# A change to a kernel

A Trainium2 kernel in Tile. Each change is traced through the code before it is run; then its result is given, and at the end why.

## The inputs

From the reference program:

~~~python
D_MODEL = 1024
BATCH = 1
SEQ = 1024
DEPTH = 1
CHUNK = 64
EPS = 1e-6
GDN_HEADS = 4
GDN_DK = 128
GDN_DV = 128
GDN_CONV = 4
ATT_HEADS = 8
ATT_DH = 64
ATT_BAND = 9
REL_CLIP = 128
D_FF = 2816
FFN_CONV = 3
KEY_A = GDN_HEADS * GDN_DK
VAL_A = GDN_HEADS * GDN_DV
WIDTH_B = ATT_HEADS * ATT_DH
IN_SIZES = (KEY_A, KEY_A, VAL_A, VAL_A, GDN_HEADS, GDN_HEADS,
            WIDTH_B, WIDTH_B, WIDTH_B, D_MODEL, D_MODEL)
IN_SPLITS = tuple(sum(IN_SIZES[:i + 1]) for i in range(len(IN_SIZES) - 1))
D_IN = sum(IN_SIZES)
CONV_A = 2 * KEY_A + VAL_A
kernel_name = "hybrid_gdn_bandattn_convffn"
_drawn_inputs = setup_inputs
def setup_inputs(seed: int = 0) -> dict:
    key = jax.random.key(seed)
    ks = jax.random.split(key, 20)
    f32 = jnp.float32
    nrm = lambda k, shape, s: jax.random.normal(k, shape, f32) * s
    gain = lambda k, shape: 1.0 + 0.02 * jax.random.normal(k, shape, f32)
    dt = jnp.exp(jax.random.uniform(ks[4], (DEPTH, GDN_HEADS), f32, np.log(1e-3), np.log(1e-1)))
    return {
        "x": nrm(ks[0], (BATCH, SEQ, D_MODEL), 1.0),
        "norm_mix_w": gain(ks[1], (DEPTH, D_MODEL)),
        "w_in": nrm(ks[2], (DEPTH, D_MODEL, D_IN), D_MODEL ** -0.5),
        "conv_qkv_w": nrm(ks[3], (DEPTH, GDN_CONV, CONV_A), GDN_CONV ** -0.5),
        "a_log": jnp.log(jax.random.uniform(ks[5], (DEPTH, GDN_HEADS), f32, 1.0, 16.0)),
        "dt_bias": dt + jnp.log(-jnp.expm1(-dt)),
        "gdn_norm_w": gain(ks[6], (DEPTH, GDN_DV)),
        "w_branch_a": nrm(ks[7], (DEPTH, VAL_A, D_MODEL), VAL_A ** -0.5),
        "w_branch_b": nrm(ks[8], (DEPTH, WIDTH_B, D_MODEL), WIDTH_B ** -0.5),
        "rel_bias": nrm(ks[9], (DEPTH, ATT_HEADS, 2 * REL_CLIP + 1), 0.5),
        "w_out": nrm(ks[10], (DEPTH, D_MODEL, D_MODEL), D_MODEL ** -0.5),
        "norm_ffn_w": gain(ks[11], (DEPTH, D_MODEL)),
        "w_up": nrm(ks[12], (DEPTH, D_MODEL, 2 * D_FF), D_MODEL ** -0.5),
        "conv_ffn_w": nrm(ks[13], (DEPTH, FFN_CONV, 2 * D_FF), FFN_CONV ** -0.5),
        "conv_ffn_b": nrm(ks[14], (DEPTH, 2 * D_FF), 0.02),
        "w_down": nrm(ks[15], (DEPTH, D_FF, D_MODEL), D_FF ** -0.5),
        "norm_final_w": gain(ks[16], (D_MODEL,)),
    }
def setup_inputs(seed=0):
    import zlib
    import numpy as np
    out = dict(_drawn_inputs(seed))
    spreads = {}
    factors = {'norm_mix_w': 4.481,
     'gdn_norm_w': 7.719,
     'norm_ffn_w': 13.458,
     'conv_ffn_b': 13.927,
     'norm_final_w': 8.202,
     'rel_bias': 3.069}
    for name, (base, spread) in spreads.items():
        noise = np.random.default_rng([zlib.crc32(name.encode()), seed]).standard_normal(out[name].shape)
        drawn = base * np.exp(spread * noise) if base else spread * noise
        out[name] = __import__('jax').numpy.asarray(drawn.astype(out[name].dtype))
    for name, factor in factors.items():
        out[name] = (out[name] * factor).astype(out[name].dtype)
    return out
~~~

## The kernel

This version passes the check below. Parts that the changes do not touch are left out, as marked.

~~~python
import itertools
import concourse.bass as bass
import concourse.tile as tile
from concourse import bass_utils, mybir
from concourse._compat import with_exitstack
from contextlib import ExitStack
F32 = mybir.dt.float32
F32R = mybir.dt.float32r
AF = mybir.ActivationFunctionType
ALU = mybir.AluOpType
AX = mybir.AxisListType
PSUM = bass.MemoryType.PSUM
DRAM = bass.MemoryType.DRAM
P = 128
D = 1024
KT = D // P
T = 1024
NT = T // P
HN = 512
CH = 64
GH = 4
AH = 8
FF = 2816
FT = FF // P
EPS = 1e-6
NEG = -1.0e30
GFILL = (1, 3, 4, 1, 0)
AFILL = (0, 0, 0)
AHEAD = 2
LEAD = 1
PRI = 4000
BAND = 640
@with_exitstack
def hybrid_kernel(ctx: ExitStack, tc: tile.TileContext, a, dbg=None):
    nc = tc.nc
    mm = nc.tensor.matmul
    dbg = dbg or {}
    def dump(name, ap):
        if name in dbg:
            nc.sync.dma_start(dbg[name], ap)
    cst = ctx.enter_context(tc.tile_pool(name="cst", bufs=1))
    wst = ctx.enter_context(tc.tile_pool(name="wst", bufs=2))
    big = ctx.enter_context(tc.tile_pool(name="big", bufs=1))
    sml = ctx.enter_context(tc.tile_pool(name="sml", bufs=8))
    stg = ctx.enter_context(tc.tile_pool(name="stg", bufs=2))
    dp = ctx.enter_context(tc.tile_pool(name="dp", bufs=1, space=DRAM))
    BH = big.tile([P, KT, T], F32R, name="BH")
    BL = big.tile([P, KT, T], F32R, name="BL")
    ident = cst.tile([P, P], F32, name="ident")
    mhalf = cst.tile([P, 16], F32, name="mhalf")
    nc.vector.memset(mhalf, -0.5)
    ones = cst.tile([P, 1], F32, name="ones")
    nc.vector.memset(ones, 1.0)
    def rsqrt(out, in_):
        n = in_.shape[-1]
        nc.gpsimd.tensor_tensor(out=out, in0=in_, in1=mhalf[:, 0:n], op=ALU.pow)
    def split(src, hi, lo, eng=None):
        nc.scalar.copy(hi, src)
        (eng or nc.gpsimd).tensor_tensor(out=lo, in0=src, in1=hi.bitcast(F32), op=ALU.subtract)
    def load_w(src):
        nk = src.shape[1]
        raw = wst.tile([P, nk, P], F32, tag="raw", name="wraw")
        nc.sync.dma_start(raw, src)
        hi = wst.tile([P, nk, P], F32R, tag="hi", name="whi")
        lo = wst.tile([P, nk, P], F32R, tag="lo", name="wlo")
        split(raw, hi, lo)
        return hi, lo
    def proj(pool, w, xh, xl, nk, halves=False):
        wh, wl = w
        ps = pool.tile([P, T], F32, tag="mm", name="psproj")
# ... lines 71 to 84 left out
    def proj_half(w, xh, xl, nk, e):
        wh, wl = w
        ps = psP.tile([P, HN], F32, tag="p", name="psph")
        s = slice(e * HN, (e + 1) * HN)
        for k in range(nk):
            mm(ps, wh[:, k, :], xh[:, k, s], start=k == 0, stop=False)
            mm(ps, wh[:, k, :], xl[:, k, s], start=False, stop=False)
            mm(ps, wl[:, k, :], xh[:, k, s], start=False, stop=k == nk - 1)
        return ps, s
    def norm_tile(t, xt, wb, pool, psum, tag):
        junk = pool.tile([P, D], F32, tag="nh", name="junk")
        ssq = sml.tile([P, 1], F32, tag="ssq", name="ssq")
        nc.scalar.activation(junk, xt, AF.Square, accum_out=ssq)
        ms = sml.tile([P, 1], F32, tag="ms", name="ms")
        nc.vector.tensor_scalar(out=ms, in0=ssq, scalar1=1.0 / D, scalar2=EPS, op0=ALU.mult, op1=ALU.add)
        rs = sml.tile([P, 1], F32, tag="rs", name="rs")
        rsqrt(rs, ms)
        ht = pool.tile([P, D], F32, tag="nh", name="ht")
        nc.vector.scalar_tensor_tensor(out=ht, in0=xt, scalar=rs, in1=wb, op0=ALU.mult, op1=ALU.mult)
        s = slice(t * P, (t + 1) * P)
        for e in range(2):
            ps = psum.tile([P, HN], F32, tag=tag, name="pst")
            for i in range(4):
                k = 4 * e + i
                nc.tensor.transpose(out=ps[:, i * P:(i + 1) * P], in_=ht[:, k * P:(k + 1) * P], identity=ident)
            pv = ps.rearrange("p (k t) -> p k t", t=P)
            ks = slice(4 * e, 4 * e + 4)
            nc.scalar.copy(BH[:, ks, s], pv)
            nc.vector.tensor_tensor(out=BL[:, ks, s], in0=pv, in1=BH.bitcast(F32)[:, ks, s], op=ALU.subtract)
    psx = ExitStack()
    psP = psx.enter_context(tc.tile_pool(name="psP", bufs=2, space=PSUM))
    psy = ExitStack()
    psa = psy.enter_context(tc.tile_pool(name="psa", bufs=3, space=PSUM))
    psc = psy.enter_context(tc.tile_pool(name="psc", bufs=3, space=PSUM))
    dO = dp.tile([GH, P, T], F32, name="dO")
    dG = dp.tile([2 * KT, P, T], F32, name="dG")
    def gate_steps(n):
        for _ in range(n):
            i = next(gates, None)
            if i is not None:
                yield from gate(i)
    def gate(i):
        w = load_w(a["w_tiles"][4 * GH + 12 + i])
        gt = stg.tile([P, T], F32, tag="gt", name="gt")
        for e in range(2):
            ps, s = proj_half(w, BH, BL, KT, e)
            nc.scalar.activation(gt[:, s], ps, AF.Tanh, scale=0.5)
            if e == 0:
                yield
        nc.sync.dma_start(dG[i], gt)
        yield
    gates = iter(range(2 * KT))
    def gate_fill(n):
        for _ in gate_steps(n):
            pass
    def weave(main, fill, n_main, n_fill, lead=0):
        done = 0
        for i, _ in enumerate(main):
            while done * n_main < (i + 1 + lead) * n_fill:
                next(fill, None)
                done += 1
        for _ in fill:
            pass
    gx = ExitStack()
    gw = gx.enter_context(tc.tile_pool(name="gw", bufs=1, reuse_waits="tile"))
    gp = gx.enter_context(tc.tile_pool(name="gp", bufs=1, reuse_waits="tile"))
    gc = gx.enter_context(tc.tile_pool(name="gc", bufs=1, reuse_waits="tile"))
    gd = gx.enter_context(tc.tile_pool(name="gd", bufs=2, space=DRAM))
    ones2 = gc.tile([P, P], F32, name="ones2")
    nc.vector.memset(ones2, 1.0)
    prm = gc.tile([P, 129], F32, name="prm")
    nc.sync.dma_start(prm, a["prm"])
    nw = prm[:, 49:57]
    ws = []
    def first_norm(e):
        s = slice(e * HN, (e + 1) * HN)
        rb = psa.tile([P, HN], F32, tag="a", name="rb")
        for i in range(4):
            xt = gp.tile([P, D], F32, tag=("Kd", "U")[i % 2], name="xt", bufs=2)
            nc.sync.dma_start(xt, a["x"][(4 * e + i) * P:(4 * e + i + 1) * P, :])
            if e == 0 and i == 0:
                nc.sync.dma_start(ident, a["consts"][:, 0:P])
            ssq = sml.tile([P, 1], F32, tag="ssq", name="ssq")
            nc.scalar.activation(xt, xt, AF.Square, accum_out=ssq)
            ms = sml.tile([P, 1], F32, tag="ms", name="ms")
            nc.vector.tensor_scalar(out=ms, in0=ssq, scalar1=1.0 / D, scalar2=EPS, op0=ALU.mult, op1=ALU.add)
            rs = sml.tile([P, 1], F32, tag="rs", name="rs")
            rsqrt(rs, ms)
            dg = gp.tile([P, P], F32, tag=("Zt", "tmp", "Z11", "B1")[i], name="dg")
            nc.vector.tensor_scalar_mul(dg, ident, rs)
            mm(rb[:, i * P:(i + 1) * P], ones2, dg, start=True, stop=True)
        if e == 0:
            ws.append(load_w(a["w_tiles"][GH]))
        for q in range(2):
            xT = gp.tile([P, 4, HN], F32, tag="WQ", name="xT", bufs=3)
            for j2 in range(2):
                k2 = 2 * q + j2
                nc.sync.dma_start(xT[:, 2 * j2:2 * j2 + 2, :],
                                  a["xT"][k2 * 256:(k2 + 1) * 256, s].rearrange("(k p) t -> p k t", p=P))
            for j in range(4):
                k = 4 * q + j
                hf = gp.tile([P, HN], F32, tag=("decb", "decT", "mb", "nL")[j], name="hf")
                nc.vector.scalar_tensor_tensor(out=hf, in0=xT[:, j, :], scalar=nw[:, k:k + 1], in1=rb,
                                               op0=ALU.mult, op1=ALU.mult)
                split(hf, BH[:, k, s], BL[:, k, s], nc.vector if j % 2 else nc.gpsimd)
    first_norm(0)
    ws.append(load_w(a["w_tiles"][0]))
    wba = prm[:, 65:129].rearrange("p (k c) -> p k c", c=8)
    wba2 = gc.tile([P, KT, 32], F32R, name="wba2")
    nc.vector.memset(wba2.bitcast(F32), 0.0)
    nc.vector.tensor_copy(wba2[:, :, 0:8], wba)
    nc.vector.tensor_tensor(out=wba2[:, :, 8:16], in0=wba, in1=wba2.bitcast(F32)[:, :, 0:8], op=ALU.subtract)
    cw = prm[:, 0:48].rearrange("p (t j) -> p t j", j=4)
    nc.vector.tensor_scalar_mul(prm[:, 0:49], prm[:, 0:49], 0.5)
    gnw = prm[:, 48:49]
# ... lines 200 to 203 left out
    first_norm(1)
    wraw, whi, wlo = (gw.tile([P, KT, P], dt, tag=tg, name="wv") for dt, tg in ((F32, "sq"), (F32R, "nKs"), (F32R, "Vs")))
    nc.sync.dma_start(wraw, a["w_tiles"][2 * GH])
    split(wraw, whi, wlo)
    ws.append((whi, wlo))
    cm = gc.tile([P, 1024], F32, name="cm")
    nc.sync.dma_start(cm, a["consts"][:, P:P + 1024])
    mle, mle_sw, mgt = cm[:, 0:128], cm[:, 128:256], cm[:, 256:384]
    chA, chB = cm[:, 384:512], cm[:, 512:640]
    mle64, mgt64 = cm[:, 640:704], cm[:, 704:768]
    E8 = cm[:, 768:1024].rearrange("p (a c) -> p a c", c=32)
    baf = gp.tile([P, T], F32, tag="zs", name="baf")
    def ba_half(e):
        s = slice(e * HN, (e + 1) * HN)
        psb = psP.tile([P, HN], F32, tag="p", name="psba")
        for k in range(KT):
            mm(psb[0:32], wba2[:, k, :], BH[:, k, s], start=k == 0, stop=False)
            mm(psb[0:32], wba2[:, k, :], BL[:, k, s], start=False, stop=k == KT - 1)
        nc.scalar.copy(baf[0:32, s], psb[0:32])
    fold = gc.tile([32, 8], F32, name="fold")
    nc.sync.dma_start(fold, a["fold"])
    def decays():
        psg = psa.tile([P, HN], F32, tag="a", name="psbat")
        for p in range(NT):
            mm(psg[:, p * 8:(p + 1) * 8], baf[0:32, p * P:(p + 1) * P], fold, start=True, stop=True)
        bav = psg[:, 0:64].rearrange("p (n c) -> p n c", c=8)
        beta = gc.tile([P, NT, GH], F32, name="beta")
        nc.scalar.activation(beta, bav[:, :, 0:GH], AF.Exp, scale=-1.0)
        nc.vector.tensor_scalar_add(beta, beta, 1.0)
        nc.vector.reciprocal(beta, beta)
        tt = gc.tile([P, NT, GH], F32, name="tt")
        nc.vector.tensor_tensor(out=tt, in0=bav[:, :, GH:8], in1=dtb.unsqueeze(1).broadcast_to([P, NT, GH]), op=ALU.add)
        mx = gc.tile([P, NT, GH], F32, name="mx")
        nc.vector.tensor_scalar_max(mx, tt, 0.0)
        na = gc.tile([P, NT, GH], F32, name="na")
        nc.vector.scalar_tensor_tensor(out=na, in0=mx, scalar=-2.0, in1=tt, op0=ALU.mult, op1=ALU.add)
        y = gc.tile([P, NT, GH], F32, name="y")
        nc.scalar.activation(y, na, AF.Exp)
        u1 = gc.tile([P, NT, GH], F32, name="u1")
        nc.vector.tensor_scalar_add(u1, y, 1.0)
        lnu = gc.tile([P, NT, GH], F32, name="lnu")
        nc.scalar.activation(lnu, u1, AF.Ln)
        dl = gc.tile([P, NT, GH], F32, name="dl")
        nc.vector.scalar_tensor_tensor(out=dl, in0=u1, scalar=-1.0, in1=y, op0=ALU.add, op1=ALU.subtract)
        ru = gc.tile([P, NT, GH], F32, name="ru")
        nc.vector.reciprocal(ru, u1)
        nc.vector.tensor_mul(dl, dl, ru)
        nc.vector.tensor_sub(lnu, lnu, dl)
        nc.vector.tensor_add(lnu, lnu, mx)
        g = gc.tile([P, NT, GH], F32, name="g")
        nc.vector.tensor_tensor(out=g, in0=lnu, in1=nea.unsqueeze(1).broadcast_to([P, NT, GH]), op=ALU.mult)
        ghi = gc.tile([P, NT, GH], F32R, name="ghi")
        glo = gc.tile([P, NT, GH], F32R, name="glo")
        split(g, ghi, glo)
        mleR = gc.tile([P, P], F32R, name="mleR")
        nc.scalar.copy(mleR, mle)
        mgtR = gc.tile([P, P], F32R, name="mgtR")
        nc.scalar.copy(mgtR, mgt)
        psd = psa.tile([P, HN], F32, tag="a", name="psdec")
        gf = g.rearrange("p n h -> p (n h)")
        for i, m in enumerate((mle, mle_sw, mgt, chA, chB)):
            mm(psd[:, i * 32:(i + 1) * 32], m, gf, start=True, stop=True)
        eg = gc.tile([P, 5, NT, GH], F32, name="eg")
        nc.scalar.activation(eg.rearrange("p f n h -> p (f n h)"), psd[:, 0:160], AF.Exp)
        dump("eg", eg.rearrange("p f n h -> p (f n h)"))
        dump("beta", beta.rearrange("p n h -> p (n h)"))
        return beta, g, ghi, glo, mleR, mgtR, eg
    ptA = []
    zts = []
    for i in range(2):
        t_ = gp.tile([P, NT, P], F32, name=f"ptA{i}")
        nc.gpsimd.memset(t_, 0.0)
        ptA.append(t_)
    for i in range(1):
        t_ = gp.tile([P, NT, P], F32, name=f"zt{i}")
        nc.gpsimd.memset(t_, 0.0)
        zts.append(t_)
    def bc3(ap, n):
        return ap.unsqueeze(2).broadcast_to([P, NT, n])
    def conv_silu(ti, out, w=None):
        w = w or load_w(a["w_tiles"][ti])
        tail = sml.tile([P, 4], F32, tag="tail", name="tail")
        for e in range(2):
            ps, s = proj_half(w, BH, BL, KT, e)
            acc = gw.tile([P, HN], F32, tag="acc", name="acc", bufs=3)
            nc.scalar.activation(acc, ps, AF.Copy, scale=cw[:, ti, 3:4])
            for j in (1, 2, 3):
                nc.vector.scalar_tensor_tensor(out=acc[:, j:HN], in0=ps[:, 0:HN - j], scalar=cw[:, ti, 3 - j:4 - j],
                                               in1=acc[:, j:HN], op0=ALU.mult, op1=ALU.add)
            if e == 0:
                nc.scalar.copy(tail, ps[:, HN - 4:HN])
            else:
                for j in (1, 2, 3):
                    nc.vector.scalar_tensor_tensor(out=acc[:, 0:j], in0=tail[:, 4 - j:4], scalar=cw[:, ti, 3 - j:4 - j],
                                                   in1=acc[:, 0:j], op0=ALU.mult, op1=ALU.add)
            th = gw.tile([P, HN], F32, tag="th", name="th", bufs=2)
            nc.scalar.activation(th, acc, AF.Tanh)
            o = out(e, s)
            if len(o.shape) == 3:
                th = th.rearrange("p (n t) -> p n t", t=P)
                acc = acc.rearrange("p (n t) -> p n t", t=P)
            nc.vector.scalar_tensor_tensor(out=o, in0=th, scalar=1.0, in1=acc, op0=ALU.add, op1=ALU.mult)
            yield
    def gdn_qkv(h, w=(None, None, None)):
        WQ = gp.tile([P, NT, 256], F32, tag="WQ", name="WQ", bufs=3)
        kf = gw.tile([P, T], F32, tag="kf", name="kf")
        vf = gw.tile([P, T], F32, tag="vf", name="vf")
        return {"h": h, "WQ": WQ, "kf": kf, "vf": vf}, [
            conv_silu(GH + h, lambda e, s: kf[:, s], w[0]),
            conv_silu(h, lambda e, s: WQ[:, 4 * e:4 * e + 4, 64:192], w[1]),
            conv_silu(2 * GH + h, lambda e, s: vf[:, s], w[2])]
    def gdn_prep(c):
        h, WQ, kf, vf = c["h"], c["WQ"], c["kf"], c["vf"]
        qv = WQ[:, :, 64:192]
        m64 = [m_.unsqueeze(1).broadcast_to([P, NT, CH]) for m_ in (mgt64, mle64)]
        gms = []
        for m_, n_ in zip(m64, ("gs", "gi")):
            gh = gp.tile([P, NT, CH], F32R, tag="gmh", name=n_ + "h")
            gl = gp.tile([P, NT, CH], F32R, tag="gml", name=n_ + "l")
            en = nc.gpsimd if n_ == "gs" else nc.vector
            en.tensor_tensor(out=gh, in0=m_, in1=bc3(ghi.bitcast(F32)[:, :, h], CH), op=ALU.mult)
            en.tensor_tensor(out=gl, in0=m_, in1=bc3(glo.bitcast(F32)[:, :, h], CH), op=ALU.mult)
            gms.append((gh.rearrange("p n j -> p (n j)"), gl.rearrange("p n j -> p (n j)")))
        nKs = gw.tile([P, NT, P], F32, tag="nKs", name="nKs")
        Kd = gp.tile([P, NT, P], F32, tag="Kd", name="Kd", bufs=2)
        Vs = gw.tile([P, NT, P], F32, tag="Vs", name="Vs")
        ssk = gp.tile([P, NT], F32, tag="ssk", name="ssk", bufs=2)
        rk = gp.tile([P, NT], F32, tag="rk", name="rk", bufs=2)
        bv = gp.tile([P, NT], F32, tag="bv", name="bv", bufs=2)
        nb = gp.tile([P, NT], F32, tag="nb", name="nb", bufs=2)
        nks = gp.tile([P, NT], F32, tag="nks", name="nks", bufs=2)
        jk = gp.tile([P, P], F32, tag="jk", name="jk")
        pks = []
        for e in range(2):
            psk = psa.tile([P, HN], F32, tag="a", name="psk")
# ... lines 339 to 355 left out
        for e in range(2):
            psv = psa.tile([P, HN], F32, tag="a", name="psv")
# ... lines 358 to 364 left out
        psd = psa.tile([P, HN], F32, tag="a", name="psd")
        mm(psd, mleR, gms[0][0], start=True, stop=False)
        mm(psd, mleR, gms[0][1], start=False, stop=True)
        decb = gp.tile([P, NT, CH], F32, tag="decb", name="decb")
        nc.scalar.activation(decb.rearrange("p n j -> p (n j)"), psd, AF.Exp)
        mb = gp.tile([P, NT, CH], F32, tag="mb", name="mb")
        nc.gpsimd.tensor_tensor(out=mb, in0=m64[0], in1=bc3(nb, CH), op=ALU.mult)
        nc.vector.tensor_mul(decb, decb, mb)
        psd2 = psa.tile([P, HN], F32, tag="a", name="psd2")
        mm(psd2, mgtR, gms[1][0], start=True, stop=False)
        mm(psd2, mgtR, gms[1][1], start=False, stop=True)
        decT = gp.tile([P, NT, CH], F32, tag="decT", name="decT")
        nc.scalar.activation(decT.rearrange("p n j -> p (n j)"), psd2, AF.Exp)
        nc.gpsimd.tensor_tensor(out=decT, in0=decT, in1=m64[1], op=ALU.mult)
        psG = psa.tile([P, HN], F32, tag="a", name="psG")
# ... lines 380 to 383 left out
        nL = gp.tile([P, NT, CH], F32, tag="nL", name="nL")
        nc.vector.tensor_tensor(out=nL, in0=psG.rearrange("p (n j) -> p n j", j=CH), in1=decb, op=ALU.mult)
        dL = gd.tile([4, NT, 32, 32], F32, tag="dL", name="dL")
# ... lines 387 to 389 left out
        Lr = gp.tile([P, 32, 32], F32, tag="Lr", name="Lr")
        nc.sync.dma_start(Lr, bass.AP(tensor=dL.tensor, offset=dL.offset, ap=[[1024, 32], [0, 4], [1, 1024]]))
        c.update(nKs=nKs, Kd=Kd, Vs=Vs, decT=decT, nL=nL, Lr=Lr)
        psQ = psa.tile([P, HN], F32, tag="a", name="psQ")
# ... lines 394 to 403 left out
    def gdn_solve(c):
        nL, Lr = c["nL"], c["Lr"]
        Zt = gp.tile([P, 8, 32], F32, tag="Zt", name="Zt")
        tmp = gp.tile([P, 8, 32], F32, tag="tmp", name="tmp")
# ... lines 408 to 413 left out
        dZ = gd.tile([4, NT, 32, 32], F32, tag="dZ", name="dZ")
# ... lines 415 to 420 left out
        Z11 = gp.tile([P, NT, 32], F32, tag="Z11", name="Z11")
        psx1 = psa.tile([P, HN], F32, tag="a", name="psB1")
        B1 = gp.tile([P, NT, 32], F32, tag="B1", name="B1")
        psx2 = psa.tile([P, HN], F32, tag="a", name="psZ21")
# ... lines 425 to 434 left out
        WQ, nKs, Vs = c["WQ"], c["nKs"], c["Vs"]
        U = gp.tile([P, NT, P], F32, tag="U", name="U", bufs=2)
        for q in range(2):
            n = slice(4 * q, 4 * q + 4)
            psW = psa.tile([P, HN], F32, tag="a", name="psW")
            for i in range(4):
                mm(psW[:, i * P:(i + 1) * P], nKs[:, 4 * q + i, :], zt[:, 4 * q + i, :], start=True, stop=True)
            w4 = psW.rearrange("p (n e i) -> p n e i", e=2, i=CH)
            for e in range(2):
                nc.scalar.copy(WQ[:, n, e * 192:e * 192 + CH], w4[:, :, e, :])
            psU = psa.tile([P, HN], F32, tag="a", name="psU")
            for i in range(4):
                mm(psU[:, i * P:(i + 1) * P], zt[:, 4 * q + i, :], Vs[:, 4 * q + i, :], start=True, stop=True)
            nc.scalar.copy(U[:, n, :], psU.rearrange("p (n d) -> p n d", d=P))
        c["U"] = U
    def gdn_chain(c):
        h, WQ, U, Kd, pt = c["h"], c["WQ"], c["U"], c["Kd"], c["pt"]
        O = gp.tile([P, NT, P], F32, tag="O", name="O")
        c["O"] = O
        S = gp.tile([P, P], F32, tag="S", name="S", bufs=3)
        nc.vector.memset(S, 0.0)
        for p in range(NT):
            for e in range(2):
                r = slice(e * CH, (e + 1) * CH)
                rx = slice((1 - e) * CH, (2 - e) * CH)
                ps = psc.tile([P, P], F32, tag="c", name="psws")
                mm(ps, WQ[:, p, e * P:(e + 1) * P], S, start=True, stop=True)
                nc.vector.tensor_add(U[r, p, :], ps[r], U[r, p, :])
                nc.scalar.activation(O[rx, p, :], ps[rx], AF.Copy, scale=eg[rx, 1, p, h:h + 1])
                ps2 = psc.tile([P, P], F32, tag="c", name="pss")
                mm(ps2, Kd[r, p, :], U[r, p, :], start=True, stop=True)
                S2 = gp.tile([P, P], F32, tag="S", name="S", bufs=3)
                nc.vector.scalar_tensor_tensor(out=S2, in0=S, scalar=eg[:, 3 + e, p, h:h + 1], in1=ps2,
                                               op0=ALU.mult, op1=ALU.add)
                S = S2
            ps3 = psc.tile([P, P], F32, tag="c", name="pso")
            mm(ps3, pt[:, p, :], U[:, p, :], start=True, stop=True)
            nc.vector.tensor_add(O[:, p, :], ps3, O[:, p, :])
            yield
    def gdn_z(c):
        h = c["h"]
        w = load_w(a["w_tiles"][3 * GH + h])
        zs = gp.tile([P, T], F32, tag="zs", name="zs")
        for e in range(2):
            ps, s = proj_half(w, BH, BL, KT, e)
            th = gw.tile([P, HN], F32, tag="th", name="zth", bufs=2)
            nc.scalar.activation(th, ps, AF.Tanh, scale=0.5)
            nc.vector.scalar_tensor_tensor(out=zs[:, s], in0=th, scalar=1.0, in1=ps, op0=ALU.add, op1=ALU.mult)
        c["zs"] = zs
    def gdn_out(c):
        h, O, zs = c["h"], c["O"], c["zs"]
        sqq = gw.tile([P, NT, P], F32, tag="sq", name="sqq")
        nc.scalar.activation(sqq, c["WQ"][:, :, 64:192], AF.Square)
        psn = psc.tile([P, 8], F32, tag="c", name="psn")
        for p in range(NT):
            mm(psn[:, p:p + 1], sqq[:, p, :], ones, start=True, stop=True)
        sx = gp.tile([P, NT], F32, tag="sx", name="sx", bufs=2)
        for e in range(2):
            nc.scalar.copy(sx[(1 - e) * CH:(2 - e) * CH], psn[e * CH:(e + 1) * CH])
        sq = gp.tile([P, NT], F32, tag="sqo", name="sqo", bufs=2)
        jk = gp.tile([P, P], F32, tag="jk", name="jk")
        for p in range(NT):
            nc.scalar.activation(jk, O[:, p, :], AF.Square, accum_out=sq[:, p:p + 1])
        nc.vector.tensor_scalar(out=sx, in0=sx, scalar1=EPS, scalar2=EPS * 128.0 * 128.0, op0=ALU.add, op1=ALU.mult)
        m = gp.tile([P, NT], F32, tag="mo", name="mo", bufs=2)
        nc.vector.tensor_add(m, sq, sx)
        nc.vector.tensor_scalar_mul(m, m, 1.0 / 128.0)
        r = gp.tile([P, NT], F32, tag="ro", name="ro", bufs=2)
        rsqrt(r, m)
        for p in range(NT):
            nc.scalar.activation(O[:, p, :], O[:, p, :], AF.Copy, scale=r[:, p:p + 1])
        oaT = stg.tile([P, T], F32, tag="gt", name="oaT")
        for q in range(2):
            ps = psc.tile([P, HN], F32, tag="c", name="psoT")
            for i in range(4):
                nc.tensor.transpose(out=ps[:, i * P:(i + 1) * P], in_=O[:, 4 * q + i, :], identity=ident)
            s = slice(q * HN, (q + 1) * HN)
            pv = ps.rearrange("p (n e t) -> p n e t", e=2, t=CH)
            zv = zs[:, s].rearrange("p (n e t) -> p n e t", e=2, t=CH)
            ov = oaT[:, s].rearrange("p (n e t) -> p n e t", e=2, t=CH)
            for e in range(2):
                nc.vector.scalar_tensor_tensor(out=ov[:, :, e, :], in0=pv[:, :, 1 - e, :], scalar=gnw[:, 0:1],
                                               in1=zv[:, :, e, :], op0=ALU.mult, op1=ALU.mult)
        nc.sync.dma_start(dO[h], oaT)
        dump(f"oaT{h}", oaT)
    c, steps = gdn_qkv(0, ws)
    cs = [c]
    for e in range(2):
# ... lines 523 to 528 left out
    for h in range(-1, GH):
        with tc.high_priority(offset=PRI):
# ... lines 531 to 536 left out
        if h >= 0:
            gdn_z(cs[h])
            with tc.high_priority(offset=PRI):
                gdn_out(cs[h])
        if h + 2 < GH:
            c, steps = gdn_qkv(h + 2)
            cs.append(c)
            for q in steps:
                for _ in q:
# ... lines 546 to 550 left out
    psS = psz.enter_context(tc.tile_pool(name="psS", bufs=2, space=PSUM, reuse_waits="tile"))
    psT = psz.enter_context(tc.tile_pool(name="psT", bufs=2, space=PSUM, reuse_waits="tile"))
    obx = ExitStack()
    obp2 = obx.enter_context(tc.tile_pool(name="obp2", bufs=1, side="right"))
    obT = obp2.tile([P, 4, T], F32, name="obT")
    ax = ExitStack()
    ap_ = ax.enter_context(tc.tile_pool(name="ap", bufs=1, reuse_waits="tile"))
    aq1 = ax.enter_context(tc.tile_pool(name="aq1", bufs=1, reuse_waits="tile"))
    aqx = ExitStack()
    aq0 = aqx.enter_context(tc.tile_pool(name="aq0", bufs=1, side="right", reuse_waits="tile"))
    PT = []
    for i in range(2):
        ph = ap_.tile([P, 6, 256], F32R, name=f"PTh{i}")
        pl = ap_.tile([P, 6, 256], F32R, name=f"PTl{i}")
        for t_ in (ph, pl):
            nc.gpsimd.memset(t_.bitcast(F32)[:, 5, 0:P], 0.0)
            nc.gpsimd.memset(t_.bitcast(F32)[:, 0, P:256], 0.0)
        PT.append((ph, pl))
    W0 = 4 * GH
    def att_qkv(pr, c):
        c["pr"] = pr
        aq = (aq0, aq1)[pr % 2]
        Q = [aq.tile([P, T], F32R, tag=f"Q{j}", name=f"Q{j}") for j in range(2)]
        Kh = [aq.tile([P, T], F32R, tag=f"Kh{j}", name=f"Kh{j}") for j in range(2)]
        Kl = aq.tile([P, T], F32R, tag="Kl", name="Kl")
        V = aq.tile([P, NT, 256], F32R, tag="V", name="V")
        Vb = V.bitcast(F32)
        vT = ap_.tile([P, T], F32, tag="vT", name="vT")
        def q_half(w, e):
            ps, s = proj_half(w, BH, BL, KT, e)
            for j in range(2):
                r = slice(j * 64, (j + 1) * 64)
                x = slice((1 - j) * 64, (2 - j) * 64)
                nc.scalar.activation(Q[j][r, s], ps[r], AF.Copy, scale=0.125)
                nc.vector.scalar_tensor_tensor(out=Q[j][x, s], in0=ps[r], scalar=0.125, in1=Q[j].bitcast(F32)[r, s],
                                               op0=ALU.mult, op1=ALU.subtract)
        def k_half(w, e):
            ps, s = proj_half(w, BH, BL, KT, e)
            for j in range(2):
                r = slice(j * 64, (j + 1) * 64)
                x = slice((1 - j) * 64, (2 - j) * 64)
                nc.scalar.copy(Kh[j][r, s], ps[r])
                nc.scalar.copy(Kh[j][x, s], ps[r])
                nc.vector.tensor_tensor(out=Kl[r, s], in0=ps[r], in1=Kh[j].bitcast(F32)[r, s], op=ALU.subtract)
        def v_half(e):
            ps = psP.tile([P, HN], F32, tag="p", name="psvt")
            for t in range(4):
                nc.tensor.transpose(out=ps[:, t * P:(t + 1) * P], in_=vT[:, (4 * e + t) * P:(4 * e + t + 1) * P],
                                    identity=ident)
            pv = ps.rearrange("p (n j d) -> p n j d", j=2, d=64)
            n = slice(4 * e, 4 * e + 4)
            for j in range(2):
                nc.scalar.copy(V[:, n, j * 192:j * 192 + 64], pv[:, :, j, :])
                nc.vector.tensor_tensor(out=V[:, n, 64 + j * 64:128 + j * 64], in0=pv[:, :, j, :],
                                        in1=Vb[:, n, j * 192:j * 192 + 64], op=ALU.subtract)
        w = load_w(a["w_tiles"][W0 + 8 + pr])
        for e in range(2):
            ps, s = proj_half(w, BH, BL, KT, e)
            nc.scalar.copy(vT[:, s], ps)
            yield
        wq = load_w(a["w_tiles"][W0 + pr])
        wk = load_w(a["w_tiles"][W0 + 4 + pr])
        c.update(Q=Q, Kh=Kh, Kl=Kl, V=V)
        q_half(wq, 0)
        yield
        v_half(0)
        k_half(wk, 0)
        yield
        v_half(1)
        q_half(wq, 1)
        yield
        k_half(wk, 1)
        yield
    def att_head(c, j):
        pr = c["pr"]
        h = 2 * pr + j
        Q, Kh, Kl, V = c["Q"][j], c["Kh"][j], c["Kl"], c["V"]
        own = slice(j * 64, (j + 1) * 64)
        bias = ap_.tile([P, BAND], F32, tag="bias", name="bias", bufs=2)
        nc.sync.dma_start(bias, a["rel"][h])
        nc.vector.memset(bias[64:128, 0:64], NEG)
        nc.vector.memset(bias[0:64, BAND - 64:BAND], NEG)
        def scores(t):
            nk = min(t + 1, 5)
            k0 = t + 1 - nk
            n = nk * P
            o = P if nk == 5 else 0
            pss = psS.tile([P, T], F32, tag="s", name="pss")
            pieces = ((0, 384), (384, 640)) if nk == 5 else ((0, max(n, 256)),)
            q = Q[:, t * P:(t + 1) * P]
            for s0, s1 in pieces:
                ks = slice(k0 * P + s0, k0 * P + s1)
                mm(pss[:, o + s0:o + s1], q, Kh[:, ks], start=True, stop=False)
            for s0, s1 in pieces:
                ks = slice(k0 * P + s0, k0 * P + s1)
                mm(pss[:, o + s0:o + s1], q[own], Kl[own, ks], start=False, stop=True)
            Sb = ap_.tile([P, BAND], F32, tag="Sb", name="Sb", bufs=4)
            st_ = sml.tile([P, 4], F32, tag="ast", name="ast")
            nc.vector.tensor_tensor_reduce(out=Sb[:, 0:n], in0=pss[:, o:o + n], in1=bias[:, BAND - n:BAND],
                                           scale=1.0, scalar=0.0, op0=ALU.add, op1=ALU.max,
                                           accum_out=st_[:, 0:1])
            nc.vector.tensor_scalar_mul(st_[:, 1:2], st_[:, 0:1], -1.0)
# ... lines 653 to 656 left out
        def weighted(t, Sb, nk, k0):
# ... lines 658 to 660 left out
            for i0 in range(0, nk, 3):
                m = min(3, nk - i0)
                psp = psT.tile([P, 384], F32, tag="t", name="psp")
# ... lines 664 to 674 left out
            pso = psT.tile([P, 256], F32, tag="t", name="pso")
# ... lines 676 to 679 left out
            cor = ap_.tile([P, 256], F32, tag="cor", name="cor")
# ... lines 681 to 685 left out
    def att_pair(c):
        todo = []
        for j in range(2):
            for sc, wt in att_head(c, j):
                todo.append((wt, sc()))
                if len(todo) > AHEAD:
                    w, x = todo.pop(0)
                    w(x)
                    yield
        for w, x in todo:
            w(x)
            yield
# ... lines 698 to 701 left out
    for pr in range(4):
        if pr == 3:
            aqx.close()
            mwa = mws.enter_context(tc.tile_pool(name="mwa", bufs=1, side="right", reuse_waits="tile"))
            oh = mwa.tile([P, 4, T], F32R, name="oh")
            ol = mwa.tile([P, 4, T], F32R, name="ol")
            for k in range(4):
                oaT = stg.tile([P, T], F32, tag="gt", name="oaT")
# ... lines 710 to 719 left out
    wo1 = wop.enter_context(tc.tile_pool(name="wo1", bufs=1, reuse_waits="tile"))
    def load_wout(k, pool):
        raw = wst.tile([P, KT, P], F32, tag="raw", name="woraw")
        nc.sync.dma_start(raw.rearrange("p k c -> p (k c)"), a["w_out"][k * P:(k + 1) * P, :])
        hi = pool.tile([P, D], F32R, name=f"woh{k}")
        lo = pool.tile([P, D], F32R, name=f"wol{k}")
        split(raw.rearrange("p k c -> p (k c)"), hi, lo, nc.vector)
        return hi, lo
    mwx = ExitStack()
    mw = mwx.enter_context(tc.tile_pool(name="mw", bufs=1, reuse_waits="tile"))
    gtp = mwx.enter_context(tc.tile_pool(name="gtp", bufs=4, reuse_waits="tile"))
    bh = mw.tile([P, 4, T], F32R, name="bh")
    bl = mw.tile([P, 4, T], F32R, name="bl")
# ... lines 733 to 735 left out
    for o in range(KT):
        wa = load_w(a["w_ba_t"][o])
        wb_ = load_w(a["w_bb_t"][o])
        for e in range(2):
            ta = gtp.tile([P, HN], F32, tag="gt", name="ta")
            nc.sync.dma_start(ta, dG[o][:, e * HN:(e + 1) * HN])
            tb = gtp.tile([P, HN], F32, tag="gt", name="tb")
# ... lines 743 to 754 left out
    wo2 = wop.enter_context(tc.tile_pool(name="wo2", bufs=1, reuse_waits="tile"))
# ... lines 756 to 758 left out
    psA = psx.enter_context(tc.tile_pool(name="psA", bufs=2, space=PSUM, reuse_waits="tile"))
    psN = psx.enter_context(tc.tile_pool(name="psN", bufs=2, space=PSUM, reuse_waits="tile"))
    xp = ctx.enter_context(tc.tile_pool(name="xp", bufs=1, side="right", reuse_waits="tile"))
    x2 = xp.tile([P, NT, D], F32, name="x2")
    with tc.tile_pool(name="n2", bufs=2, reuse_waits="tile") as n2:
        wf = n2.tile([P, D], F32, tag="wf", name="wf", bufs=1)
        nc.sync.dma_start(wf, a["norm_ffn_w"].partition_broadcast(P))
        for t in range(NT):
            nc.sync.dma_start(x2[:, t, :], a["x"][t * P:(t + 1) * P, :])
            ps = psA.tile([P, D], F32, tag="mm", name="psout")
# ... lines 769 to 781 left out
    psF = ctx.enter_context(tc.tile_pool(name="psF", bufs=4, space=PSUM, reuse_waits="tile"))
    fc = ctx.enter_context(tc.tile_pool(name="fc", bufs=1, reuse_waits="tile"))
    fw = ctx.enter_context(tc.tile_pool(name="fw", bufs=2, reuse_waits="tile"))
    cf = fc.tile([P, 2 * FT, 3], F32, name="cf")
    nc.sync.dma_start(cf, a["conv_ffn"])
    nc.vector.tensor_scalar_mul(cf[:, 0:FT, :], cf[:, 0:FT, :], 0.5)
    bf = fc.tile([P, 2 * FT], F32, name="bf")
    nc.sync.dma_start(bf, a["conv_ffn_b"])
    nc.vector.tensor_scalar_mul(bf[:, 0:FT], bf[:, 0:FT], 0.5)
    wn = fc.tile([P, D], F32, name="wn")
    nc.sync.dma_start(wn, a["norm_final_w"].partition_broadcast(P))
    def ff_conv(i):
        ps = proj(psF, load_w(a["w_up"][i]), BH, BL, KT, i % FT == 0)
        y = fw.tile([P, T], F32, tag="y", name="yf", bufs=4)
        nc.scalar.activation(y, ps, AF.Identity, scale=cf[:, i, 2:3], bias=bf[:, i:i + 1])
        for j in (1, 2):
            nc.vector.scalar_tensor_tensor(out=y[:, j:T], in0=ps[:, 0:T - j], scalar=cf[:, i, 2 - j:3 - j],
                                           in1=y[:, j:T], op0=ALU.mult, op1=ALU.add)
        return y
    def ff_act(f):
        yg = ff_conv(f)
        th = fw.tile([P, T], F32, tag="y", name="thf", bufs=4)
# ... lines 804 to 807 left out
        ah = fw.tile([P, T], F32R, tag="ah", name="ah", bufs=4)
        al = fw.tile([P, T], F32R, tag="al", name="al", bufs=4)
        split(yu, ah, al)
        raw = wst.tile([P, KT, P], F32, tag="raw", name="wdraw")
        rv = raw.rearrange("p k c -> p (k c)")
        nc.sync.dma_start(rv, a["w_down"][f * P:(f + 1) * P, :])
        wh = fw.tile([P, D], F32R, tag="wh", name="wdh", bufs=4)
        wl = fw.tile([P, D], F32R, tag="wl", name="wdl", bufs=4)
        split(rv, wh, wl)
        return ah, al, wh, wl
    def ff_down(grp, last):
        for t in range(NT):
            s = slice(t * P, (t + 1) * P)
            ps = psF.tile([P, D], F32, tag="mm", name="psd")
# ... lines 822 to 828 left out
            if last:
                jk = fw.tile([P, D], F32, tag="y", name="jkf", bufs=4)
                ssq = sml.tile([P, 1], F32, tag="ssq", name="ssqf")
                nc.scalar.activation(jk, x2[:, t, :], AF.Square, accum_out=ssq)
                ms = sml.tile([P, 1], F32, tag="ms", name="msf")
                nc.vector.tensor_scalar(out=ms, in0=ssq, scalar1=1.0 / D, scalar2=EPS, op0=ALU.mult, op1=ALU.add)
                rs = sml.tile([P, 1], F32, tag="rs", name="rsf")
                rsqrt(rs, ms)
                ot = fw.tile([P, D], F32, tag="y", name="ot", bufs=4)
                nc.vector.scalar_tensor_tensor(out=ot, in0=x2[:, t, :], scalar=rs, in1=wn, op0=ALU.mult, op1=ALU.mult)
                nc.sync.dma_start(a["out"][t * P:(t + 1) * P, :], ot)
    G = 2
# ... lines 841 to 851 left out
    def col_tiles(w):
        k, n = w.shape
        return np.ascontiguousarray(w.reshape(k // P, P, n // P, P).transpose(2, 1, 0, 3))
# ... lines 855 to 858 left out
    r["w_tiles"] = col_tiles(np.concatenate([w_in[:, :nq], w_in[:, nq + 8:]], axis=1))
# ... lines 860 to 876 left out
    same = (i[:, None] // CH) == (i[None, :] // CH)
    le = same & (i[:, None] <= i[None, :])
    gt = same & (i[:, None] > i[None, :])
# ... lines 880 to 887 left out
def kernel(**inputs):
    import concourse.bacc as bacc
    nc = bacc.Bacc("TRN2", target_bir_lowering=False, num_devices=1,
                   dynamic_dma_scratch_size=1024)
    arrays = layout(inputs)
    a = {n: nc.dram_tensor(n, v.shape, mybir.dt.from_np(v.dtype), kind="ExternalInput").ap() for n, v in arrays.items()}
    a["out"] = nc.dram_tensor("out_0_dram", (T, D), F32, kind="ExternalOutput").ap()
    with tile.TileContext(nc) as tc:
        hybrid_kernel(tc, a)
    r = bass_utils.run_bass_kernel_spmd(nc, [arrays], core_ids=[0])
    return r.results[0]["out_0_dram"].reshape(1, T, D)
~~~

## The check

Each version is built for the chip and then run in the instruction-level simulator with its race detector on. The run must end, and the outputs must be finite and agree with the reference within bounds. A version can fail by a data race, a semaphore race, a deadlock, NaN or inf, wrong values, a read of memory that it has not written, or a refusal by the build. The simulator fills memory that was never written with NaN and refuses most reads of bytes that still belong to an earlier tile. Tile gives a tile its slot at its first write; tiles of one tag take their slots in the order in which the code first writes them, while other ready work may be reordered; a deadlock over slots is found when the kernel is built.

## Change 1, to the kernel above

~~~diff
--- before.py
+++ after.py
@@ -128,7 +128,8 @@
         gt = stg.tile([P, T], F32, tag="gt", name="gt")
         for e in range(2):
             ps, s = proj_half(w, BH, BL, KT, e)
-            nc.scalar.activation(gt[:, s], ps, AF.Tanh, scale=0.5)
+            nc.vector.tensor_mul(gt[:, s], ps, rb[:, s])
+            nc.scalar.activation(gt[:, s], gt[:, s], AF.Tanh, scale=0.5)
             if e == 0:
                 yield
         nc.sync.dma_start(dG[i], gt)
@@ -155,15 +156,29 @@
     prm = gc.tile([P, 129], F32, name="prm")
     nc.sync.dma_start(prm, a["prm"])
     nw = prm[:, 49:57]
+    rb = cst.tile([P, T], F32, name="rb")
     ws = []
-    def first_norm(e):
+    def first_split(e, wk=None):
         s = slice(e * HN, (e + 1) * HN)
-        rb = psa.tile([P, HN], F32, tag="a", name="rb")
+        for q in range(2):
+            xT = gp.tile([P, 4, HN], F32, tag="WQ", name="xT", bufs=3)
+            if wk:
+                wk(q)
+            for j2 in range(2):
+                k2 = 2 * q + j2
+                nc.sync.dma_start(xT[:, 2 * j2:2 * j2 + 2, :],
+                                  a["xT"][k2 * 256:(k2 + 1) * 256, s].rearrange("(k p) t -> p k t", p=P))
+            for j in range(4):
+                k = 4 * q + j
+                nc.scalar.activation(BH[:, k, s], xT[:, j, :], AF.Copy, scale=nw[:, k:k + 1])
+                nc.vector.scalar_tensor_tensor(out=BL[:, k, s], in0=xT[:, j, :], scalar=nw[:, k:k + 1],
+                                               in1=BH.bitcast(F32)[:, k, s], op0=ALU.mult, op1=ALU.subtract)
+    def first_rms(e):
+        s = slice(e * HN, (e + 1) * HN)
+        psr = psa.tile([P, HN], F32, tag="a", name="psrb")
         for i in range(4):
             xt = gp.tile([P, D], F32, tag=("Kd", "U")[i % 2], name="xt", bufs=2)
             nc.sync.dma_start(xt, a["x"][(4 * e + i) * P:(4 * e + i + 1) * P, :])
-            if e == 0 and i == 0:
-                nc.sync.dma_start(ident, a["consts"][:, 0:P])
             ssq = sml.tile([P, 1], F32, tag="ssq", name="ssq")
             nc.scalar.activation(xt, xt, AF.Square, accum_out=ssq)
             ms = sml.tile([P, 1], F32, tag="ms", name="ms")
@@ -172,25 +187,22 @@
             rsqrt(rs, ms)
             dg = gp.tile([P, P], F32, tag=("Zt", "tmp", "Z11", "B1")[i], name="dg")
             nc.vector.tensor_scalar_mul(dg, ident, rs)
-            mm(rb[:, i * P:(i + 1) * P], ones2, dg, start=True, stop=True)
-        if e == 0:
-            ws.append(load_w(a["w_tiles"][GH]))
-        for q in range(2):
-            xT = gp.tile([P, 4, HN], F32, tag="WQ", name="xT", bufs=3)
-            for j2 in range(2):
-                k2 = 2 * q + j2
-                nc.sync.dma_start(xT[:, 2 * j2:2 * j2 + 2, :],
-                                  a["xT"][k2 * 256:(k2 + 1) * 256, s].rearrange("(k p) t -> p k t", p=P))
-            for j in range(4):
-                k = 4 * q + j
-                hf = gp.tile([P, HN], F32, tag=("decb", "decT", "mb", "nL")[j], name="hf")
-                nc.vector.scalar_tensor_tensor(out=hf, in0=xT[:, j, :], scalar=nw[:, k:k + 1], in1=rb,
-                                               op0=ALU.mult, op1=ALU.mult)
-                split(hf, BH[:, k, s], BL[:, k, s], nc.vector if j % 2 else nc.gpsimd)
-    first_norm(0)
+            mm(psr[:, i * P:(i + 1) * P], ones2, dg, start=True, stop=True)
+        nc.scalar.copy(rb[:, s], psr)
+    wraw = wst.tile([P, KT, P], F32, tag="raw", name="wraw")
+    whi = wst.tile([P, KT, P], F32R, tag="hi", name="whi")
+    wlo = wst.tile([P, KT, P], F32R, tag="lo", name="wlo")
+    def first_w(q):
+        k = slice(4 * q, 4 * q + 4)
+        nc.sync.dma_start(wraw[:, k], a["w_tiles"][GH][:, k])
+        split(wraw[:, k], whi[:, k], wlo[:, k], nc.vector)
+    first_split(0, first_w)
+    ws.append((whi, wlo))
     ws.append(load_w(a["w_tiles"][0]))
+    nc.sync.dma_start(ident, a["consts"][:, 0:P])
+    first_rms(0)
     wba = prm[:, 65:129].rearrange("p (k c) -> p k c", c=8)
-    wba2 = gc.tile([P, KT, 32], F32R, name="wba2")
+    wba2 = gp.tile([P, KT, 32], F32R, tag="mb", name="wba2")
     nc.vector.memset(wba2.bitcast(F32), 0.0)
     nc.vector.tensor_copy(wba2[:, :, 0:8], wba)
     nc.vector.tensor_tensor(out=wba2[:, :, 8:16], in0=wba, in1=wba2.bitcast(F32)[:, :, 0:8], op=ALU.subtract)
@@ -201,25 +213,28 @@
     nea = prm[:, 61:65]
     nc.scalar.activation(nea, nea, AF.Exp)
     nc.vector.tensor_scalar_mul(nea, nea, -1.0)
-    first_norm(1)
     wraw, whi, wlo = (gw.tile([P, KT, P], dt, tag=tg, name="wv") for dt, tg in ((F32, "sq"), (F32R, "nKs"), (F32R, "Vs")))
     nc.sync.dma_start(wraw, a["w_tiles"][2 * GH])
     split(wraw, whi, wlo)
     ws.append((whi, wlo))
-    cm = gc.tile([P, 1024], F32, name="cm")
-    nc.sync.dma_start(cm, a["consts"][:, P:P + 1024])
+    first_split(1)
+    first_rms(1)
+    cm = gp.tile([P, 640], F32, tag="O", name="cm")
+    nc.sync.dma_start(cm, a["consts"][:, P:P + 640])
     mle, mle_sw, mgt = cm[:, 0:128], cm[:, 128:256], cm[:, 256:384]
     chA, chB = cm[:, 384:512], cm[:, 512:640]
-    mle64, mgt64 = cm[:, 640:704], cm[:, 704:768]
-    E8 = cm[:, 768:1024].rearrange("p (a c) -> p a c", c=32)
+    cn = gc.tile([P, 384], F32, name="cn")
+    nc.sync.dma_start(cn, a["consts"][:, P + 640:P + 1024])
+    mle64, mgt64 = cn[:, 0:64], cn[:, 64:128]
+    E8 = cn[:, 128:384].rearrange("p (a c) -> p a c", c=32)
     baf = gp.tile([P, T], F32, tag="zs", name="baf")
     def ba_half(e):
         s = slice(e * HN, (e + 1) * HN)
-        psb = psP.tile([P, HN], F32, tag="p", name="psba")
+        psb = psa.tile([P, HN], F32, tag="a", name="psba")
         for k in range(KT):
             mm(psb[0:32], wba2[:, k, :], BH[:, k, s], start=k == 0, stop=False)
             mm(psb[0:32], wba2[:, k, :], BL[:, k, s], start=False, stop=k == KT - 1)
-        nc.scalar.copy(baf[0:32, s], psb[0:32])
+        nc.vector.tensor_mul(baf[0:32, s], psb[0:32], rb[0:32, s])
     fold = gc.tile([32, 8], F32, name="fold")
     nc.sync.dma_start(fold, a["fold"])
     def decays():
@@ -282,20 +297,21 @@
         return ap.unsqueeze(2).broadcast_to([P, NT, n])
     def conv_silu(ti, out, w=None):
         w = w or load_w(a["w_tiles"][ti])
-        tail = sml.tile([P, 4], F32, tag="tail", name="tail")
+        prev = None
         for e in range(2):
             ps, s = proj_half(w, BH, BL, KT, e)
-            acc = gw.tile([P, HN], F32, tag="acc", name="acc", bufs=3)
-            nc.scalar.activation(acc, ps, AF.Copy, scale=cw[:, ti, 3:4])
+            u = gw.tile([P, 4 + HN], F32, tag="u", name="u", bufs=2)
+            if e == 0:
+                nc.gpsimd.memset(u[:, 0:4], 0.0)
+            else:
+                nc.gpsimd.tensor_copy(u[:, 0:4], prev[:, HN:HN + 4])
+            nc.vector.tensor_mul(u[:, 4:], ps, rb[:, s])
+            prev = u
+            acc = gw.tile([P, HN], F32, tag="acc", name="acc", bufs=2)
+            nc.scalar.activation(acc, u[:, 4:], AF.Copy, scale=cw[:, ti, 3:4])
             for j in (1, 2, 3):
-                nc.vector.scalar_tensor_tensor(out=acc[:, j:HN], in0=ps[:, 0:HN - j], scalar=cw[:, ti, 3 - j:4 - j],
-                                               in1=acc[:, j:HN], op0=ALU.mult, op1=ALU.add)
-            if e == 0:
-                nc.scalar.copy(tail, ps[:, HN - 4:HN])
-            else:
-                for j in (1, 2, 3):
-                    nc.vector.scalar_tensor_tensor(out=acc[:, 0:j], in0=tail[:, 4 - j:4], scalar=cw[:, ti, 3 - j:4 - j],
-                                                   in1=acc[:, 0:j], op0=ALU.mult, op1=ALU.add)
+                nc.vector.scalar_tensor_tensor(out=acc, in0=u[:, 4 - j:4 - j + HN], scalar=cw[:, ti, 3 - j:4 - j],
+                                               in1=acc, op0=ALU.mult, op1=ALU.add)
             th = gw.tile([P, HN], F32, tag="th", name="th", bufs=2)
             nc.scalar.activation(th, acc, AF.Tanh)
             o = out(e, s)
@@ -478,8 +494,9 @@
         for e in range(2):
             ps, s = proj_half(w, BH, BL, KT, e)
             th = gw.tile([P, HN], F32, tag="th", name="zth", bufs=2)
-            nc.scalar.activation(th, ps, AF.Tanh, scale=0.5)
-            nc.vector.scalar_tensor_tensor(out=zs[:, s], in0=th, scalar=1.0, in1=ps, op0=ALU.add, op1=ALU.mult)
+            nc.vector.tensor_mul(zs[:, s], ps, rb[:, s])
+            nc.scalar.activation(th, zs[:, s], AF.Tanh, scale=0.5)
+            nc.vector.scalar_tensor_tensor(out=zs[:, s], in0=th, scalar=1.0, in1=zs[:, s], op0=ALU.add, op1=ALU.mult)
         c["zs"] = zs
     def gdn_out(c):
         h, O, zs = c["h"], c["O"], c["zs"]
@@ -578,6 +595,7 @@
         vT = ap_.tile([P, T], F32, tag="vT", name="vT")
         def q_half(w, e):
             ps, s = proj_half(w, BH, BL, KT, e)
+            nc.vector.tensor_mul(ps, ps, rb[:, s])
             for j in range(2):
                 r = slice(j * 64, (j + 1) * 64)
                 x = slice((1 - j) * 64, (2 - j) * 64)
@@ -586,6 +604,7 @@
                                                op0=ALU.mult, op1=ALU.subtract)
         def k_half(w, e):
             ps, s = proj_half(w, BH, BL, KT, e)
+            nc.vector.tensor_mul(ps, ps, rb[:, s])
             for j in range(2):
                 r = slice(j * 64, (j + 1) * 64)
                 x = slice((1 - j) * 64, (2 - j) * 64)
@@ -606,7 +625,7 @@
         w = load_w(a["w_tiles"][W0 + 8 + pr])
         for e in range(2):
             ps, s = proj_half(w, BH, BL, KT, e)
-            nc.scalar.copy(vT[:, s], ps)
+            nc.vector.tensor_mul(vT[:, s], ps, rb[:, s])
             yield
         wq = load_w(a["w_tiles"][W0 + pr])
         wk = load_w(a["w_tiles"][W0 + 4 + pr])
~~~

### Trace

1. The diff, hunk by hunk.
 - gate: a Vector multiply of PSUM by `rb` into `gt`, then Tanh in place.
 - `rb`: a `cst` tile [P,1024], 4096 B.
 - `first_norm` becomes `first_split` (xT in "WQ"; writes BH, BL) and `first_rms` ("Kd"/"U", four small tags, a psa bank; writes `rb`).
 - `first_w` loads the head-0 K weights in halves into "raw"/"hi"/"lo". The `ident` load moves.
 - `wba2` moves to gp tag "mb", `cm` shrinks to 640 columns in tag "O", and `cn` takes the other 384.
 - `ba_half` uses psa and multiplies by `rb`.
 - conv_silu: `tail` (sml, 8 buffers) is replaced by `u` (gw, tag "u", `bufs=2`); acc goes from 3 buffers to 2.
 - gdn_z, q_half, k_half and the v loop multiply by `rb`.

2. Is the algebra kept? `first_split` stores nw·x as BH, with BL = nw·x − BH. The RMS factor depends only on the token, so it can be applied to columns after projection. The printed proj_half readers of the first norm are gate, conv_silu, gdn_z and att q, k, v; each multiplies by `rb[:, s]`, and ba_half multiplies by `rb[0:32, s]`. `ones2` times a diagonal of rs puts rs[t] on all 128 partitions, so `rb` is a full broadcast. norm_tile later rewrites BH and BL for the FFN, which uses no `rb`. The values agree.

3. Who writes `rb` and `ident` before a read? `nc.scalar.copy(rb[:, s], psr)` runs for e=0 and e=1 ahead of the call `gdn_qkv(0, ws)` and its steps. `gate` reads `rb` by closure and is called only later. The `ident` DMA is placed before `first_rms(0)`, its first reader. The first call of `first_w` precedes the rebinding of `wraw, whi, wlo` to gw tiles, so it sees the wst tiles. These reads are covered.

4. Are the operands legal? `nc.vector.tensor_mul(ps, ps, rb[:, s])` has one PSUM input, one SBUF input and an fp32 PSUM output. The Trainium skill's PSUM page permits one PSUM tensor input to VectorE and 4-byte writes. The GpSimd memset and copy touch only `u`, which is in SBUF. No rule is broken.

5. Can `wba2` in "mb" or `cm` in "O" be displaced too soon? `wba2` is read by ba_half, which fills `baf`, which decays reads; gdn_prep, the next writer of "mb", needs ghi and glo from decays. `cm` columns 0:640 are read as mle, mle_sw, mgt, chA and chB inside decays, while `O` is first written in gdn_chain. mle64, mgt64 and E8 live on in `cn`, at 0:64, 64:128 and 128:384, which match old columns 640:1024. Both reuses are ordered by dataflow.

6. Does space hold? Growth in the gdn phase: rb 4096, u 2×2080 = 4160, less cm−cn 2560, wba2 1024, acc 2048, tail 256: about +2368 B. The printed tiles sum as follows.
 - cst 4704, wst 24576, big 65536, sml about 1024, stg 8192: 104032.
 - gw: 12288 + 8192 + 4096 + 4160 + 4096 = 32832.
 - gp about 84544; gc about 5824.
 - Total about 227232 B.
 The skill gives 224 KiB active, 229376 B; with the 1024 named by `dynamic_dma_scratch_size=1024` taken off, 228352 would remain. Tight but below that, with unseen tiles not counted. No refusal is shown.

7. Is the convolution indexing right? Data sits in u[4:516]. For j=1 the source is u[3:515], for j=3 it is u[1:513]. For e=0 columns 0:4 are zero; for e=1 they receive `prev[:, HN:HN + 4]`, columns 512:516, the last four tokens of half 0. Correct for one generator run alone.

8. How long does each `u` live, and does `bufs=2` suffice? In half 0 `u` is written, then `prev = u`. Control leaves at `yield`. In half 1 a new `u` is made, and its first write is `nc.gpsimd.tensor_copy(u[:, 0:4], prev[:, HN:HN + 4])`, the last read of the old one. So a half-0 `u` stays live across the yield, and its last reader is itself the first write of another "u" tile.
 Run to its end, one generator needs two slots: half 0 in slot 0, half 1 in slot 1, and slot 0 is released by that copy. For later heads `for q in steps:` / `for _ in q:` drives each generator to its end, so two slots serve.

9. How is head 0 driven? The printed lines are `c, steps = gdn_qkv(0, ws)`, `cs = [c]`, `for e in range(2):`; the loop body is left out. An outer loop over the halves e around three generators that yield once per half points to advancing K, Q and V by one half per e. The weights agree: K and Q occupy both "hi"/"lo" slots of wst, and V is placed separately in "sq", "nKs", "Vs", so that all three are held at once. The old `tail` sat in sml with eight slots, room enough for three live tails.
 Trip by trip in that order:
 - e=0, K: u0 takes slot 0, held until K's half 1.
 - e=0, Q: u1 takes slot 1, held until Q's half 1.
 - e=0, V: `nc.gpsimd.memset(u[:, 0:4], 0.0)` is the first write of u2, and both slots are held. It needs u0 released.
 - e=1, K: the releasing reader of u0 is `tensor_copy` into u3, also tag "u". u3 is first written after u2 in code order, so it cannot take a slot ahead of u2.
 u2 waits on u0's release, the release waits on u3's slot, and u3 stands behind u2. That is a cycle over slots. Moving other ready work cannot break it, because tiles of one tag are first written in code order.

10. Does acc at 2 buffers or `th` add a second cycle? Both die inside one half, before the yield, so two slots rotate freely. psa's three banks are short-lived in the printed uses. Nothing further there.

11. Weighing. Algebra, legality and the two tag reuses hold, and the printed space total stays below the bound. The fault met first is the "u" tag: three half-0 tiles live across yields with two slots. It rests on the half-by-half drive of head 0, whose body is unseen but which the outer `for e in range(2)` and the three weights held together indicate strongly. If so, it is certain on every schedule and should be found when the kernel is built. The forecast is a deadlock over slots.

Verdict before the run: it deadlocks (chance of passing: 14 in 100).

### Result

The version deadlocked.

~~~text
DeadlockException: Deadlock detected!
Tile u_402 (needed by I-403, InstMemset from kernel.py::305) is waiting for a slot of tag 'u' (without tag= or offset=, a tile's tag is its name) of pool 'gw' (bufs=2); all of that tag's slots are held by u_312, u_348.
Tile tmp_1439 (needed by I-1440, InstTensorCopy from kernel.py::424) is waiting for a slot of tag 'tmp' (without tag= or offset=, a tile's tag is its name) of pool 'gp' (bufs=1); all of that tag's slots are held by tmp_717.
Tile Zt_1438 (needed by I-1441, InstTensorCopy from kernel.py::425) is waiting for a slot of tag 'Zt' (without tag= or offset=, a tile's tag is its name) of pool 'gp' (bufs=1); all of that tag's slots are held by Zt_716.
Tile psph_449 (needed by I-450, InstMatmult from kernel.py::90) is waiting for a slot of tag 'p' of pool 'psP' (bufs=2); all of that tag's slots are held by psph_377, psph_413.
Tile whi_940 (needed by I-942, InstTensorCopy from kernel.py::58) is waiting for a slot of tag 'hi' of pool 'wst' (bufs=2); all of that tag's slots are held by whi_139, whi_862.
Tile wraw_1094 (needed by I-1095, InstDMACopy from kernel.py::63) is waiting for a slot of tag 'raw' of pool 'wst' (bufs=2); all of that tag's slots are held by wraw_1016, wraw_938.
Tile gih_593 (needed by I-595, InstTensorTensor from kernel.py::340) is waiting for a slot of tag 'gmh' of pool 'gp' (bufs=1); all of that tag's slots are held by gsh_589.
Tile gil_594 (needed by I-596, InstTensorTensor from kernel.py::341) is waiting for a slot of tag 'gml' of pool 'gp' (bufs=1); all of that tag's slots are held by gsl_590.
If the tiles on a line above must be live at the same time, raise bufs= for their tag or give some of them another tag.
  line 914, in kernel: with tile.TileContext(nc) as tc:
~~~

## Trying a fix

Steps 8 and 9 found this: `u_402`, written by the `InstMemset` I-403, is V's half-0 tile; `u_312` and `u_348` are K's and Q's, in both slots of "u". The repair carries only four columns across the yield, since four slots would add 4160 B to step 6's total.

~~~diff
--- before.py
+++ after.py
@@ -298,5 +298,5 @@
     def conv_silu(ti, out, w=None):
         w = w or load_w(a["w_tiles"][ti])
-        prev = None
+        tail = gw.tile([P, 4], F32, tag="tail", name="tail", bufs=4)
         for e in range(2):
             ps, s = proj_half(w, BH, BL, KT, e)
@@ -305,7 +305,8 @@
                 nc.gpsimd.memset(u[:, 0:4], 0.0)
             else:
-                nc.gpsimd.tensor_copy(u[:, 0:4], prev[:, HN:HN + 4])
+                nc.gpsimd.tensor_copy(u[:, 0:4], tail)
             nc.vector.tensor_mul(u[:, 4:], ps, rb[:, s])
-            prev = u
+            if e == 0:
+                nc.gpsimd.tensor_copy(tail, u[:, HN:HN + 4])
             acc = gw.tile([P, HN], F32, tag="acc", name="acc", bufs=2)
             nc.scalar.activation(acc, u[:, 4:], AF.Copy, scale=cw[:, ti, 3:4])
~~~

Every `u` now dies inside its half, so two slots rotate. At most three tails are live, in four slots, and half 1 allocates no tail. Four padded 32 B slots add 128 B, in the gdn phase only: about 227360 B against step 6's 228352. The waits on "tmp", "Zt", "p", "hi" and "raw" look like consequences. The risks left are left-out tiles in the space total, `rb`'s 4096 B in later phases, and a hidden fault. Chance of passing: 79 in 100.

The patched version passed the check.

The pass confirms that a short carry in place of the half-0 `u` ends the deadlock; the patched version was not run on a chip. Naming the K, Q and V tiles rested on the left-out loop that drives head 0. The patch cures the fault and keeps the rest of the change, giving up only the direct read of `prev` for one more small copy. `sml`, which held `tail` before, is another printed place for it.

## Why change 1 failed

The deciding rule is the check's own: tiles of one tag are first written in code order, so a half-1 copy cannot take a slot ahead of an earlier memset of the same tag. Before the change `tail` was the only scratch tile for the convolution that crossed the yield, in sml with `bufs=8`, and it had no write in half 1. The old `acc` and `th` died within a half.

On a chip. The build stops while the instructions are being ordered, so no program exists and nothing reaches a chip.

The trace in hindsight. Step 9 decided it, from the facts of step 8: two held slots, a memset waiting for a third, and a releasing copy that is itself a later "u" write. The result shows the memset and both holders, which supports the half-by-half drive that step 9 inferred from a left-out loop body.

Step 6 holds in its gc term, "gc about 5824". The printed gc tiles are ones2 512, prm 516, cn 1536, mleR and mgtR 1024, eg 640, and twelve [P, NT, GH] tiles at 128 B, 1536, with fold 32: 5796, or 5824 with prm padded to 544, a multiple of 32 bytes. The patched version keeps the other tile shapes and adds only `tail`, 16 bytes of data in each of its four buffers in gw, so its pass settles that the space is sufficient for the check. It also bears out the algebra of step 2 and the tap indexing of step 7 in the simulator.

To carry over. When a tile in a generator becomes the carry across a yield, count how many generators are advanced together and compare with its tag's bufs. If the carry's last reader is the first write of another tile of that tag, one slot more than that count is needed: with three generators, three slots of "u" would still have left the first half-1 copy without a slot.
